# A change to a kernel

A Trainium2 kernel in raw Bass. Each change is traced through the code before it is run; then its result is given, and at the end why.

## The inputs

From the reference program:

~~~python
D_MODEL = 1024
BATCH = 1
SEQ = 256
DEPTH = 2
DEC_BATCH = 8
DEC_SEQ = 4
PAST_LEN = 1024
PAGE_SIZE = 128
HEAD_DIM = 64
N_HEADS_A = D_MODEL // (2 * HEAD_DIM)
N_HEADS_B = D_MODEL // (2 * HEAD_DIM)
W_A = N_HEADS_A * HEAD_DIM
W_B = N_HEADS_B * HEAD_DIM
MIX_WIDTH = W_A + W_B
SPLITS = (W_A, 2 * W_A, 3 * W_A, 3 * W_A + W_B, 3 * W_A + 2 * W_B)
DILATED_BRANCHES = ((128, 1), (512, 4), (2048, 16))
MAX_WINDOW = 2048
Q_BLOCK = 128
D_FF = 2816
N_EXPERTS = 8
TOP_K = 2
D_FF_EXPERT = 3584
N_DENSE = (DEPTH + 1) // 2
N_MOE = DEPTH // 2
DEEPNORM_ALPHA = (2 * DEPTH) ** 0.25
DEEPNORM_BETA = (8 * DEPTH) ** -0.25
SB_BIAS_INIT = -7.0
LN_EPS = 1e-5
RMS_EPS = 1e-6
kernel_name = 'hybrid_dilated_stickbreaking_decode_step'
~~~

The reference program's inputs, by name, type and shape:

~~~text
x_prompt: float32 [1, 256, 1024]
x_sample: float32 [8, 4, 1024]
cache_sb_k: float32 [2, 80, 128, 8, 64]
cache_sb_v: float32 [2, 80, 128, 8, 64]
cache_swa_k: float32 [2, 8, 1024, 8, 64]
cache_swa_v: float32 [2, 8, 1024, 8, 64]
page_table: int32 [8, 8]
w_in: float32 [2, 1024, 3072]
sb_bias: float32 [2, 8]
g_mix_a: float32 [2, 512]
g_mix_b: float32 [2, 512]
w_o: float32 [2, 1024, 1024]
ln_mix_g: float32 [2, 1024]
ln_mix_b: float32 [2, 1024]
ln_ffn_g: float32 [2, 1024]
ln_ffn_b: float32 [2, 1024]
w_gate: float32 [1, 1024, 2816]
w_up: float32 [1, 1024, 2816]
w_down: float32 [1, 2816, 1024]
w_router: float32 [1, 1024, 8]
we_gate: float32 [1, 8, 1024, 3584]
we_up: float32 [1, 8, 1024, 3584]
we_down: float32 [1, 8, 3584, 1024]
~~~

## The kernel

This version passes the check below. Parts that the changes do not touch are left out, as marked.

~~~python
from contextlib import ExitStack
import numpy as np
import concourse.bass as bass
from concourse import mybir
F32 = mybir.dt.float32
I32 = mybir.dt.int32
ALU = mybir.AluOpType
ACT = mybir.ActivationFunctionType
AX = mybir.AxisListType.X
P = 128
D = 1024
KD = D // P
SEQ, NS, DEC = 256, 8, 4
LAYERS = 2
HEADS, HD = 8, 64
HP = HEADS // 2
WID = HEADS * HD
PAST, PAGE = 1024, 128
PAGES = PAST // PAGE
SAMPLE = NS * DEC
ROWS = (P, P, SAMPLE)
T = len(ROWS)
TOK = SEQ + SAMPLE
FF, FFE, EXPERTS = 2816, 3584, 8
CH = 512
FPC = CH // P
SLOT = KD * CH
NSLOT = 7
# ... lines 29 to 36 stand in the diff
SPARSE = 512
SWA_TILES = 5
SWA_KEYS = SWA_TILES * P
KTILES = PAGES + SWA_TILES
GSEQ = P // SAMPLE
GROUPS = NS // GSEQ
SCALE = HD ** -0.5
ALPHA = (2 * LAYERS) ** 0.25
LN_EPS, RMS_EPS = 1e-5, 1e-6
BIG = 1e34
NEG = -1e30
BRANCHES = ((128, 1), (512, 4), (2048, 16))
def position_tables():
    def ln_count(dist):
        n = sum((dist % d == 0) & (dist <= w) for w, d in BRANCHES)
        return np.where((dist >= 0) & (n > 0), np.log(np.maximum(n, 1)), NEG)
    q, k = np.arange(P)[:, None], np.arange(P)[None, :]
    dist = np.concatenate([q - k, q - k + P, q - k], 1)
    slopes = 2.0 ** (-8.0 * np.arange(1, HEADS + 1) / HEADS)
    col = np.arange(SWA_KEYS)
    dense = SPARSE + (SWA_TILES - 1) * (col % P) + col // P
    s = col - (PAST - SPARSE)
    row = np.where(s < 0, dense, 16 * (s % 32) + s // 32)
    far = PAST + np.arange(DEC)[:, None] - row[None, :]
    past = -slopes[:, None, None] * far[None] + ln_count(far)[None]
    i, seq, owner, j = (a.reshape(s) for a, s in ((np.arange(DEC), (DEC, 1, 1, 1)), (np.arange(NS), (1, NS, 1, 1)),
                                                 (np.arange(NS), (1, 1, NS, 1)), (np.arange(DEC), (1, 1, 1, DEC))))
    own = np.where(seq == owner, ln_count(i - j), NEG)
    new_a = -slopes[:, None, None, None, None] * (i - j)[None] + own[None]
    new_b = np.broadcast_to(np.where((seq == owner) & (j < i), 0.0, NEG), new_a.shape)
    r = np.arange(P)
    head, of_group, query = 2 * (r // SAMPLE) + r % 8 // DEC, r % SAMPLE // 8, r % DEC
# ... lines 69 to 73 left out
    tabs = {
# ... lines 75 to 86 left out
        "block_pos": np.broadcast_to(np.array([pos for pos, _ in BLOCK_LIST])[None, :, None], (P, BLOCKS, EXPERTS)),
        "block_first": np.broadcast_to(np.array([BT * k for _, k in BLOCK_LIST])[None, :, None], (P, BLOCKS, EXPERTS)),
        "spill_number": np.broadcast_to(np.arange(SPILL)[None, :, None], (P, SPILL, EXPERTS)),
        "pos_number": np.broadcast_to(np.arange(EXPERTS)[None, :, None], (P, EXPERTS, EXPERTS)),
        "cap_number": np.broadcast_to(np.array(CAP)[None, :, None], (P, EXPERTS, EXPERTS)),
# ... lines 92 to 110 left out
DENSE_CHUNKS = [(c, min(FPC, FF // P - FPC * c)) for c in range(-(-FF // CH))]
DENSE_F = FF // P
DOWN_WHOLE = len(DENSE_CHUNKS) - 2
# ... lines 114 to 119 left out
SAMPLE_UNIT = PROJ_STEPS.index(("sample", None))
PROJ_COPIES = PROJ_UNITS + len(KV_CHUNKS) - 1
WO_UNITS = 2 * (T - 1) + 1
def last_use(c):
    return max([x + 1 for x, step in enumerate(PROJ_STEPS) if step[0] == c] + [SAMPLE_UNIT + 1] * (c in KV_CHUNKS))
# ... lines 125 to 136 left out
def attention_order():
    steps, turned = [], None
    for phase in range(4):
        g = phase % GROUPS
        for n in range(NU):
            if phase == 1 and n == NU - 3:
                steps += [("turn", 0, 0), ("turn", 0, 1)]
# ... lines 144 to 147 left out
            for kind in ("probs", "score"):
                heads = [h for h, at in enumerate(HEAD_PLACES[kind]) if at == (phase, n)]
# ... lines 150 to 153 left out
                steps.append(("weigh", phase - 1))
        if phase < 2:
            steps += [("new_keys", g), ("take_scores", g)]
        else:
            if phase == 2:
                steps += [("turn", 1, 0), ("turn", 1, 1)]
            steps.append(("select", g))
    return steps + [("sum", turned)]
ORDER = attention_order()
def before(kind, step):
    return sum(x[0] == kind for x in ORDER[:ORDER.index(step)])
HEAD_ORDER = [(1, h) for h in range(HEADS)] + [(0, h) for h in range(HEADS)]
UNITS_OF = {"key": 4, "probs": 1}
UNIT_AT, ATT_UNITS = {}, 0
for _step in ORDER:
    UNIT_AT[_step] = ATT_UNITS
    ATT_UNITS += 2 + _step[2] if _step[0] == "turn" else UNITS_OF.get(_step[0], 0)
TP_BANK = {}
for _step in ORDER:
    for _x in range(2 + _step[2] if _step[0] == "turn" else UNITS_OF.get(_step[0], 0)):
        _u = UNIT_AT[_step] + _x
        _k = sum(y[0] == "key" for y in ORDER[:ORDER.index(_step)])
        TP_BANK[_u] = (0, 1, 7)[(4 * _k + _x) % 3] if _step[0] == "key" else None
for _u in range(ATT_UNITS):
    if TP_BANK[_u] is None:
        TP_BANK[_u] = next(b for b in (0, 1) if b != TP_BANK.get(_u - 1))
SCORES = GROUPS * (NU + 1)
OUTS = 4 * GROUPS
LOADS_OF = [{"far": DEC, "near": 1, "half": PAGES // 2}[x[0]] for _ in range(GROUPS) for x in KEY_UNITS]
LOADS_OF += [PAGES // 2 if m else DEC if c == SWA_TILES - 1 else 1 for _ in range(GROUPS) for m, c in VALUE_UNITS]
def unit_landed(L, n):
# ... lines 185 to 191 stand in the diff
    return [c for c in (2 * p, 2 * p + 1) if c < MOE_CHUNKS]
def scattered(steps):
    out, ready, fresh = [], [], []
    for step in steps:
        out.append(step)
        if step[0] in ("G", "U", "D"):
            out += ready[:1]
            ready = ready[1:] + fresh
            fresh = []
        if step[0] == "D" and MOE_STEPS[step[1]][2] == STAGES - 1:
            fresh = [("scatter", step[2], t) for t in range(T)]
    return out + ready + fresh
# ... lines 204 to 225 stand in the diff
            steps.append(("G", at, b))
            if x == 0:
                steps += after_first[at]
        for x, b in enumerate(mine):
            steps.append(("U", at, b))
            if x:
                steps.append(("T", at, mine[x - 1]))
        steps += mid[at]
        for x, b in enumerate(mine):
            if x == max(0, len(mine) - 2):
                steps.append(("T", at, mine[-1]))
            steps.append(("D", at, b))
        steps += end[at]
    return scattered(steps)
MOE_ORDER = expert_order()
def numbered(kinds, sizes=None):
    at, n = {}, 0
    for step in MOE_ORDER:
        if step[0] in kinds:
            at[step] = n
            n += (sizes or {}).get(step[0], 1)
    return at, n
GU_AT, GU_ALL = numbered("GU")
G_AT, G_ALL = numbered("G")
D_AT, D_ALL = numbered("D")
PAIR_BANK = {"T": 1, "gather": 2, "turn": 1, "scatter": 2}
PB_AT, PB_ALL = numbered(PAIR_BANK, PAIR_BANK)
PB_ACT, PB_ACT_ALL = numbered(("T", "gather", "turn"), PAIR_BANK)
ADD_AT, ADD_ALL = numbered(("scatter",), PAIR_BANK)
PB_FREED = {}
# ... lines 256 to 262 stand in the diff
LOADS = [(at, what, c) for at, (_, _, p) in enumerate(MOE_STEPS) for what in "gud" for c in chunks_of(p)]
STEP_LOADS = 3 * MOE_CHUNKS
LOAD_AT = {x: n for n, x in enumerate(LOADS)}
SPILL_LOADS = [(p, what, c) for p in range(STAGES) for what in "gud" for c in chunks_of(p)]
def hybrid_decode_step(nc, ins, outs):
    y_p, y_s, sbk_p, sbv_p, sbk_s, sbv_s, swk_p, swv_p, swk_s, swv_s = outs
    ctx = ExitStack()
    with ctx:
        def sb(name, shape, dt=F32):
            return ctx.enter_context(nc.sbuf_tensor(name, shape, dt))
        def sem(name):
            return ctx.enter_context(nc.semaphore(name))
        ring = sb("ring", [P, NSLOT * SLOT])
        xT = sb("xT", [P, KD * TOK])
        x_tok = sb("x_tok", [P, T, D])
        kv_or_h = sb("kv_or_h", [P, DENSE_F * TOK])
        q_or_o = sb("q_or_o", [P, KD * TOK])
        k_or_ln = sb("k_or_ln", [P, KD * TOK])
        o_or_acc = sb("o_or_acc", [P, T, D])
        prompt_tab = sb("prompt_tab", [P, 3, 3 * P])
        past_bias = sb("past_bias", [P, SWA_KEYS])
        new_bias = sb("new_bias", [P, 2, GROUPS, SAMPLE])
        ident = sb("ident", [P, P])
        sb_probT = sb("sb_probT", [P, GSEQ, PAGES + 1, SAMPLE])
        swa_probT = sb("swa_probT", [P, GSEQ, SWA_TILES + 1, SAMPLE])
        own_head = sb("own_head", [P, HEADS])
        token_of = sb("token_of", [P, GROUPS, SAMPLE])
        g_mix = sb("g_mix", [P, LAYERS, KD])
        sb_bias = sb("sb_bias", [P, LAYERS, HEADS])
        row_head = sb("row_head", [P, HEADS])
        sb_bias_rows = sb("sb_bias_rows", [P, LAYERS])
        stats = sb("stats", [P, 2, 8])
# ... lines 295 to 300 left out
        def bank(b, n=1):
            return psum[:, b * CH:(b + n) * CH]
# ... lines 303 to 307 left out
        ln_gb = k_or_ln[:, 0:2 * D].rearrange("p (a d) -> p a d", a=2)
# ... lines 309 to 312 left out
        for L in range(LAYERS):
            half_slot, stage_slot, work_slot = (ring[:, x * SLOT:(x + 1) * SLOT] for x in WORK_SLOTS[L])
            places = [ring[:, x * SLOT + h * SLOT // 2:x * SLOT + (h + 1) * SLOT // 2]
# ... lines 316 to 321 left out
            att.append(dict(
                units=[x.rearrange("p (a b) -> p a b", b=WID) for x in places],
# ... lines 324 to 332 left out
        XG = FPC * 2 * BT
        xg = [kv_or_h[:, a * XG:(a + 1) * XG].rearrange("p (j h s) -> p j h s", j=FPC, h=2) for a in range(8)]
        hidT = [kv_or_h[:, (8 + a) * XG:(9 + a) * XG].rearrange("p (j h s) -> p j h s", j=FPC, h=2) for a in range(3)]
        pick = kv_or_h[:, 11 * XG:11 * XG + T * P].rearrange("p (t s) -> p t s", t=T)
# ... lines 337 to 339 left out
        y_sb = [q_or_o[:, 2 * CH:3 * CH], q_or_o[:, 3 * CH:4 * CH], extra[:, 0:CH]]
        probs_sb, probs_swa = (x[:, :, :, :].rearrange("p s a b -> p (s a b)") for x in (sb_probT, swa_probT))
        pickT = [x[:, a * TOK:(a + 1) * TOK] for x, n in ((probs_sb, 4), (probs_swa, 2), (past_bias, 2)) for a in range(n)]
# ... lines 343 to 390 left out
        pick_ready = sem("pick_ready")
        e_gu, e_exp, e_used, e_down = sem("expert_gate_up"), sem("expert_exp"), sem("expert_used"), sem("expert_down")
        pb_full, pb_act, y_copied, added = sem("pair_banks_full"), sem("pair_banks_copied"), sem("y_copied"), sem("scatter_added")
# ... lines 394 to 422 left out
        for L in range(LAYERS):
# ... lines 424 to 431 left out
            if L == 0:
                n = 0
                wg, wu = (ins[w][0].rearrange("(k p) f -> p k f", p=P) for w in ("w_gate", "w_up"))
                for c, m in DENSE_CHUNKS:
                    for b, w in enumerate((wg, wu)):
# ... lines 437 to 454 left out
        moe_end = [moe_base[s] + len(range(CYCLE[1].index(s), len(LOADS), NSLOT)) for s in range(NSLOT)]
        def spill_loaded(eng, p, what, c, i):
            n = SPILL_LOADS.index((p, what, c))
# ... lines 458 to 464 left out
        def projection_used(L, slot):
            c = PROJ_SLOTS[L].index(slot)
# ... lines 467 to 471 left out
        def load_pages(eng, L, dst, name, loaded, numbers):
            cache = ins[name][L].rearrange("b n h d -> b n (h d)")
            for j, page in enumerate(numbers):
# ... lines 475 to 498 left out
        def _(sp):
# ... lines 500 to 513 left out
            names = {key: n for n, (key, *_) in enumerate(stream)}
# ... lines 515 to 517 left out
            for a, name in enumerate(("distance", "ln_branches", "strict_mask")):
# ... lines 519 to 526 left out
            for L in range(LAYERS):
# ... lines 528 to 532 left out
                for n in range(2 * NU):
# ... lines 534 to 536 left out
                    if what[0] == "half":
                        first = PAGES * (GSEQ * g + what[1]) + PAGES // 2 * what[2]
                        numbers = page_numbers(sp, range(first, first + PAGES // 2)) if g else held[first:first + PAGES // 2]
# ... lines 540 to 569 left out
                for a, name in enumerate(("ln_mix_g", "ln_mix_b")):
                    sp.dma_start(ln_gb[:, a, :], ins[name][L].partition_broadcast(P)).then_inc(ln_in, 16)
                if L == 0:
                    first = names[L, "g", 0]
                    for n in range(first, names[L, "d", 0]):
                        load(n)
                    sp.wait_ge(ln_done, 2 * T * L + T)
                    for a, name in enumerate(("ln_ffn_g", "ln_ffn_b")):
# ... lines 578 to 580 left out
            def weights_of(what, c, e):
                if what == "d":
                    return wed[bass.ds(e, 1), :, FPC * c:FPC * (c + 1), :].rearrange("o p k f -> (o p) k f")
                return we["gu".index(what)][bass.ds(e, 1), :, :, c * CH:(c + 1) * CH].rearrange("o p k f -> (o p) k f")
            def expert_load(n, e):
                at, what, c = LOADS[n]
# ... lines 587 to 589 left out
                else:
                    before_at, before_what, _ = LOADS[n - NSLOT]
                    last = blocks_of(MOE_STEPS[before_at][1])[-1]
                    if before_what == "d":
                        sp.wait_ge(e_down, D_AT["D", before_at, last] + 1)
                    else:
                        sp.wait_ge(e_gu, GU_AT["GU"["gu".index(before_what)], before_at, last] + 1)
                sp.dma_start(slot_view(s, FPC if what == "d" else KD), weights_of(what, c, e)).then_inc(w_loaded[s], 16)
            def spill_load(n, e, i):
                p, what, c = SPILL_LOADS[n]
                s = ring_slot(n)
                if n >= NSLOT:
                    q, before_what, _ = SPILL_LOADS[n - NSLOT]
                    if before_what == "d":
                        sp.wait_ge(o_down, STAGES * i + (q + 1))
                    else:
                        sp.wait_ge(o_gu, 2 * STAGES * i + (2 * q + 1 + "gu".index(before_what)))
                sp.dma_start(slot_view(s, FPC if what == "d" else KD), weights_of(what, c, e)).then_inc(w_loaded[s], 16)
            sp.wait_ge(masked, 2 * HEADS * LAYERS)
            for dst, name in ((earlier, "earlier"), (ones, "ones"), (slot_number, "slot_number"),
                              (descending, "descending"), (is_token, "is_token"), (key_base, "key_base"),
                              (block_pos, "block_pos"), (block_first, "block_first"), (spill_number, "spill_number"),
                              (pos_number, "pos_number"), (cap_number, "cap_number"), (expert_number, "expert_number")):
                sp.dma_start(dst, ins[name]).then_inc(router_in, 16)
            sp.dma_start(w_router, ins["w_router"][0].rearrange("(k p) e -> p k e", p=P)).then_inc(router_in, 16)
            def planned(at):
                return sp.value_load(plan[0:1, at:at + 1] if isinstance(at, int) else plan[0:1, bass.ds(at, 1)],
                                     min_val=0, max_val=EXPERTS - 1)
            first = next(n for n, (at, _, _) in enumerate(LOADS) if at == 1)
            for n in range(first):
                expert_load(n, 0)
            sp.wait_ge(ln_done, 2 * T + T)
# ... lines 622 to 631 stand in the diff
            with sp.Fori(0, SPILL) as i:
                with sp.If(i < count):
                    e = planned(i + (1 + EXPERTS))
                    sp.wait_ge(o_added, 6 * i + 6)
                    for n in range(len(SPILL_LOADS)):
                        spill_load(n, e, i)
            for t, dst in enumerate((y_p[0, 0:P, :], y_p[0, P:SEQ, :], y_s.rearrange("b t d -> (b t) d"))):
                sp.wait_ge(ln_done, 2 * T * LAYERS - T + t + 1)
                sp.dma_start(dst, x_tok[0:ROWS[t], t, :]).then_inc(stored_y, 16)
            sp.wait_ge(stored_y, 16 * T)
        @block.gpsimd
        def _(pool):
            copies = [(src[L].rearrange("b n h d -> b (n h d)"), dst[L].rearrange("b n h d -> b (n h d)"), b)
                      for L in range(LAYERS)
                      for src, dst in ((ins["cache_swa_k"], swk_s), (ins["cache_swa_v"], swv_s)) for b in range(NS)]
            def shift(done, value):
                src, dst, b = copies.pop(0)
                n = (PAST - DEC) * WID
                pool.wait_ge(done, value)
                pool.dma_start(dst[b, 0:n].rearrange("(a c) -> a c", a=240),
                               src[b, DEC * WID:PAST * WID].rearrange("(a c) -> a c", a=240)).then_inc(shifted, 16)
            for L in range(LAYERS):
                pool.wait_ge(proj_free, PROJ_COPIES * (L + 1))
                if L == 0:
                    pool.wait_ge(tables_in, 16 * 11)
                for g, (prompt, sample) in enumerate(((swk_p, None), (swv_p, None), (sbk_p, sbk_s), (sbv_p, sbv_s))):
                    for t in range(2):
                        pool.dma_start(prompt[L, 0, t * P:(t + 1) * P].rearrange("t h d -> t (h d)"), kv[:, t, g, :])\
                            .then_inc(stored_kv, 16)
                    if sample is not None:
                        pool.dma_start(sample[L].rearrange("b t h d -> (b t) (h d)"), kv[0:SAMPLE, 2, g, :])\
                            .then_inc(stored_kv, 16)
                for w, out in enumerate((swk_s, swv_s)):
# ... lines 665 to 679 left out
        def _(pe):
# ... lines 681 to 686 left out
            def token_to_feature(u, src):
                for t, ready in enumerate(src):
# ... lines 689 to 697 left out
            for L in range(LAYERS):
                pe.wait_ge(tp_free, tp_at[L, "k"])
                for unit, (c, n) in enumerate(PROJ_STEPS, PROJ_UNITS * L):
# ... lines 701 to 733 left out
                def head_scores(n):
# ... lines 735 to 737 left out
                    bank6_free(n, before("sum", ("score", n)))
# ... lines 739 to 747 left out
                def head_sum(n):
                    m, h = HEAD_ORDER[n]
                    pe.wait_ge(tp_free, units + UNIT_AT["probs", n] + 1)
                    bank6_free(before("score", ("sum", n)), n)
# ... lines 752 to 794 left out
                def turn(g, m):
                    u = units + UNIT_AT["turn", g, m]
# ... lines 797 to 806 left out
                def value_unit(g, n):
                    m, c = VALUE_UNITS[n]
                    pT, tiles, vnew = (sb_probT, PAGES, kv[0:SAMPLE, 2, 3, :]) if m else (swa_probT, SWA_TILES, kv[0:SAMPLE, 2, 1, :])
                    if c == 0:
                        pe.wait_ge(tp_free, units + UNIT_AT["turn", g, m] + 2 + m)
# ... lines 812 to 834 left out
                for step in ORDER:
# ... lines 836 to 846 left out
                    elif step[0] == "turn":
                        turn(step[1], step[2])
# ... lines 849 to 857 left out
                for t in range(T - 1):
                    for c, w in enumerate(w_o):
# ... lines 860 to 863 left out
                for k in range(KD // 2):
                    for c, w in enumerate(w_o):
# ... lines 866 to 874 left out
                if L == 0:
                    for c, m in DENSE_CHUNKS:
                        wg, wu = arrived(pe, (L, "g", c)), arrived(pe, (L, "u", c))
                        for j in range(m):
# ... lines 879 to 881 left out
                            for a, w in enumerate((wg, wu)):
# ... lines 883 to 909 left out
                    rest = [(c, m, arrived(pe, (L, "d", c))) for c, m in DENSE_CHUNKS[DOWN_WHOLE:]]
                    for t in range(T):
                        for c, m, w in rest:
# ... lines 913 to 936 left out
            def gather_rows(b):
                for t in range(T):
                    for h in range(2):
                        last = pe.matmul(b[BT * h:BT * h + BT, :], pick[0:ROWS[t], t, 0:BT],
                                         x_tok[0:ROWS[t], t, h * CH:(h + 1) * CH], start=t == 0, stop=t == T - 1)
                return last
            def turn_pick(b):
                for t in range(T):
                    last = pe.transpose(b[:, t * P:t * P + ROWS[t]], pick[0:ROWS[t], t, :], ident[0:ROWS[t], 0:ROWS[t]])
                return last
            def turn_tiles(b, src, n):
                for j in range(n):
                    last = pe.transpose(b[:, j * P:(j + 1) * P], src[:, j * P:(j + 1) * P], ident[:, :])
                return last
            def gate_or_up(b, x, w):
                width = CH if len(w) == 2 else CH // 2
                for k in range(KD):
                    for h in range(2):
                        moving = w[h][:, k, :] if len(w) == 2 else w[0][:, k, h * width:(h + 1) * width]
                        last = pe.matmul(b[BT * h:BT * h + BT, 0:width], x[:, k % FPC, k // FPC, :], moving,
                                         start=k == 0, stop=k == KD - 1)
                return last
            def down_rows(b, hT_of, w, first, final):
                per = FPC * len(w) // 2
                for half in range(2):
                    for j in range(per):
                        f = w[half][:, j, :] if len(w) == 2 else w[0][:, per * half + j, :]
                        for h in range(2):
                            last = pe.matmul(b[BT * h:BT * h + BT, :], hT_of[:, j, half, :], f[:, h * CH:(h + 1) * CH],
                                             start=first and half == 0 and j == 0, stop=final and half == 1 and j == per - 1)
                return last
            def scatter_rows(b, pT, y, t, h):
                rows = slice(BT * h, BT * h + BT)
                return pe.matmul(b[0:ROWS[t], :], pT[rows, t * P:t * P + ROWS[t]], y[rows, :], start=True, stop=True)
# ... lines 971 to 977 stand in the diff
                    pe.wait_ge(pb_act, PB_ACT["gather", step[1]] + 1)
                    turn_tiles(pair_bank(PB_AT[step]), xstage, FPC).then_inc(pb_full, 1)
                elif step[0] in "GU":
                    _, at, b = step
                    _, pos, p = MOE_STEPS[at]
                    q = GU_AT[step]
                    if p == 0:
                        pe.wait_ge(pb_act, PB_ACT["turn", b] + 1)
                    if q >= 2:
                        pe.wait_ge(e_used, q - 1)
                    w = [expert_loaded(pe, at, "gu"["GU".index(step[0])], c) for c in chunks_of(p)]
                    gate_or_up(bank(4 + q % 2), xg[b % 8], w).then_inc(e_gu, 1)
                elif step[0] == "T":
                    _, at, b = step
                    pe.wait_ge(e_used, GU_AT["U", at, b] + 1)
                    turn_tiles(pair_bank(PB_AT[step]), hid[WHICH[b]], FPC * len(chunks_of(MOE_STEPS[at][2])) // 2)\
                        .then_inc(pb_full, 1)
                elif step[0] == "D":
                    _, at, b = step
                    p = MOE_STEPS[at][2]
# ... lines 998 to 1014 stand in the diff
            count = pe.value_load(plan[0:1, 0:1], min_val=0, max_val=SPILL)
            with pe.Fori(0, SPILL) as i:
                with pe.If(i < count):
                    copies = FPC - 1 + STAGES
                    pe.wait_ge(o_pick, i + 1)
                    pe.wait_ge(o_added, 6 * i + 6)
                    gather_rows(bank(6)).then_inc(o_full, 1)
                    turn_pick(bank(7)).then_inc(o_full, 1)
                    pe.wait_ge(o_copied2, copies * i + 2)
                    turn_tiles(bank(6), xstage, FPC).then_inc(o_full, 1)
                    for p in range(STAGES):
                        pe.wait_ge(o_copied2, copies * i + (3 + p))
                        gate_or_up(bank(4), xg[0], [spill_loaded(pe, p, "g", c, i) for c in chunks_of(p)]).then_inc(o_gu, 1)
                        gate_or_up(bank(5), xg[0], [spill_loaded(pe, p, "u", c, i) for c in chunks_of(p)]).then_inc(o_gu, 1)
                        pe.wait_ge(o_used, 2 * STAGES * i + (2 * p + 2))
                        turn_tiles(bank(6), hid[0], FPC * len(chunks_of(p)) // 2).then_inc(o_full, 1)
                        pe.wait_ge(o_copied2, copies * i + (4 + p))
                        down_rows(bank(0), hidT[0], [spill_loaded(pe, p, "d", c, i) for c in chunks_of(p)],
                                  p == 0, p == STAGES - 1).then_inc(o_down, 1)
                    pe.wait_ge(o_y, i + 1)
                    for t in range(T):
                        for h in range(2):
                            scatter_rows(bank((6, 4, 1)[t] + h), pickT[0], y_sb[0], t, h).then_inc(o_scat, 1)
        @block.scalar
        def _(act):
            st = Steps(act, act_step)
            def copy_unit(u, dst, src):
                act.wait_ge(tp_full, u + 1)
                act.copy(dst, src(tp(u))).then_inc(tp_free, 1)
            def to_feature(u, dst, gains=None):
                for t in range(T):
                    r = ROWS[t]
                    for g in range(2):
# ... lines 1048 to 1051 left out
                        if gains is None:
                            act.copy(out, src).then_inc(tp_free, 1)
# ... lines 1054 to 1058 left out
            for L in range(LAYERS):
# ... lines 1060 to 1068 left out
                def head_exponentials(n):
# ... lines 1070 to 1072 left out
                    if m == 0:
                        for q, cols in enumerate((slice(0, P), slice(P, 3 * P))):
# ... lines 1075 to 1079 left out
                def weight_tiles(pT, first, n):
                    return pT[:, :, first:first + n, :].rearrange("p s j (a x) -> p s (j a) x", a=HP)\
# ... lines 1082 to 1094 left out
                for step in ORDER:
# ... lines 1096 to 1113 left out
                    elif step[0] == "turn":
# ... lines 1115 to 1121 left out
                        else:
# ... lines 1123 to 1125 left out
                            act.copy(weight_tiles(swa_probT, 4, 1), of_rows(b[:, 0:P]))
                            act.copy(weight_tiles(swa_probT[0:SAMPLE], 5, 1), of_rows(b[0:SAMPLE, P:2 * P])).then_inc(tp_free, 1)
# ... lines 1128 to 1153 left out
                    to_feature(tp_at[L, "ffn"], xTv)
            act.wait_ge(logits_copied, 1)
            act.activation(vals[:, :, 3:4], vals[:, :, 2:3], ACT.Exp).then_inc(gate_exped, 1)
            def columns(p):
                return CH if len(chunks_of(p)) == 2 else CH // 2
            def flat(x):
                return x.rearrange("p j h s -> p (j h s)")
            for step in MOE_ORDER:
                if step[0] == "gather":
                    u, b = PB_AT[step], step[1]
                    act.wait_ge(pb_full, u + 1)
                    act.copy(xstage, bank(6 + u % 2)).then_inc(pb_act, 1)
                    act.wait_ge(pb_full, u + 2)
                    act.copy(pickT[b % 8], bank(6 + (u + 1) % 2)[:, 0:TOK]).then_inc(pb_act, 1)
                elif step[0] == "turn":
                    u = PB_AT[step]
                    act.wait_ge(pb_full, u + 1)
                    act.copy(flat(xg[step[1] % 8]), bank(6 + u % 2)).then_inc(pb_act, 1)
                elif step[0] == "G":
                    q, g = GU_AT[step], G_AT[step]
                    n = columns(MOE_STEPS[step[1]][2])
                    act.wait_ge(e_gu, q + 1)
                    if g >= 2:
                        act.wait_ge(e_used, GU_AT[next(x for x in G_AT if G_AT[x] == g - 2)] + 1)
                    act.activation(gate_r[g % 2][:, 0:n], bank(4 + q % 2)[:, 0:n], ACT.Exp, scale=-1.0).then_inc(e_exp, 1)
                elif step[0] == "T":
                    u, n, x = PB_AT[step], columns(MOE_STEPS[step[1]][2]), WHICH[step[2]]
                    last = last_before(MOE_ORDER, step, lambda y: y[0] == "D" and WHICH[y[2]] == x)
                    if last is not None:
                        act.wait_ge(e_down, D_AT[last] + 1)
                    act.wait_ge(pb_full, u + 1)
                    act.copy(flat(hidT[x])[:, 0:n], bank(6 + u % 2)[:, 0:n]).then_inc(pb_act, 1)
# ... lines 1186 to 1194 stand in the diff
                with act.If(i < count):
                    full = FPC - 1 + STAGES
                    act.wait_ge(o_full, full * i + 1)
                    act.copy(xstage, bank(6)).then_inc(o_copied2, 1)
                    act.wait_ge(o_full, full * i + 2)
                    act.copy(pickT[0], bank(7)[:, 0:TOK]).then_inc(o_copied2, 1)
                    act.wait_ge(o_full, full * i + 3)
                    act.copy(flat(xg[0]), bank(6)).then_inc(o_copied2, 1)
                    for p in range(STAGES):
                        n = columns(p)
                        act.wait_ge(o_gu, 2 * STAGES * i + (2 * p + 1))
                        act.activation(gate_r[0][:, 0:n], bank(4)[:, 0:n], ACT.Exp, scale=-1.0).then_inc(o_exp, 1)
                        act.wait_ge(o_full, full * i + (4 + p))
                        act.copy(flat(hidT[0])[:, 0:n], bank(6)[:, 0:n]).then_inc(o_copied2, 1)
                    act.wait_ge(o_down, STAGES * i + STAGES)
                    act.copy(y_sb[0], bank(0)).then_inc(o_y, 1)
            for t in range(T):
                act.wait_ge(var_ready, 3 * T + t + 1)
                act.activation(norm[0:ROWS[t], t, 23:24], norm[0:ROWS[t], t, 22:23], ACT.Sqrt).then_inc(ln_root, 1)
        @block.vector
        def _(v):
            st = Steps(v, dve_step)
            def add_quarters(h, done):
                x = x_tok[0:SAMPLE, T - 1, h * CH:(h + 1) * CH]
                st.did(v.scalar_tensor_tensor(x, x, ALPHA, bank(6)[quarter(h, 0), :], ALU.mult, ALU.add))
                v.tensor_tensor(x, x, bank(6)[quarter(h, 1), :], ALU.add).then_inc(done, 1)
            def layer_norm(t, base, gb_in, st):
                r = ROWS[t]
                x = x_tok[0:r, t, :]
                n = norm[0:r, t, :]
                for h in range(2):
                    st.did(v.bn_stats(n[:, 6 + 6 * h:12 + 6 * h], x[:, h * CH:(h + 1) * CH]))
# ... lines 1227 to 1233 left out
            for L in range(LAYERS):
                for unit, (c, n) in enumerate(PROJ_STEPS, PROJ_UNITS * L):
# ... lines 1236 to 1240 left out
                    elif c in KV_CHUNKS:
                        v.tensor_copy(kv[:, n, KV_CHUNKS.index(c), :], b).then_inc(proj_free, 1)
# ... lines 1243 to 1432 left out
            def make_pick(rank, done, steps):
                for t in range(T):
                    last = v.tensor_scalar(pick[0:ROWS[t], t, :], slot_number[0:ROWS[t], :], rank(t), None, ALU.is_equal)
# ... lines 1436 to 1442 left out
            for n, hot in enumerate((hot1, hot2)):
# ... lines 1444 to 1464 left out
            make_pick(lambda t: ranks[0:ROWS[t], t, 0:1], pick_ready, st)
            def each(x, n):
                return x.unsqueeze(1).to_broadcast([P, n, EXPERTS])
            tokens, key, pos, cap, extra_blocks, upto, first = (per_expert[:, a, :] for a in range(7))
# ... lines 1469 to 1471 left out
            st.did(v.reduce_sum(pos.unsqueeze(2), square, AX))
            st.did(v.tensor_tensor(at_pos, pos_number, each(pos, EXPERTS), ALU.is_equal))
# ... lines 1474 to 1476 left out
            st.did(v.reduce_sum(cap.unsqueeze(2), square.rearrange("p q e -> p e q"), AX))
            st.did(v.tensor_scalar(extra_blocks, tokens, 0.0, None, ALU.is_gt))
            for p in range(1, -(-TOK // BT)):
                st.did(v.scalar_tensor_tensor(extra_blocks, tokens, float(BT * p), extra_blocks, ALU.is_gt, ALU.add))
            st.did(v.tensor_tensor(extra_blocks, extra_blocks, cap, ALU.subtract))
            st.did(v.tensor_scalar(extra_blocks, extra_blocks, 0.0, None, ALU.max))
            st.did(v.tensor_scalar(first, extra_blocks, 0.0, None, ALU.mult))
            st.did(v.tensor_tensor_scan(upto, extra_blocks, first, 0.0, ALU.add, ALU.add))
            st.did(v.tensor_tensor(first, upto, extra_blocks, ALU.subtract))
            spill_of, spill_first, spill_wide = (x[:, BLOCKS:NI, :] for x in (of_item, first_rank, wide))
            st.did(v.tensor_tensor(spill_first, spill_number, each(first, SPILL), ALU.subtract))
            st.did(v.tensor_tensor(spill_of, spill_first, each(extra_blocks, SPILL), ALU.is_lt))
            st.did(v.tensor_scalar(spill_wide, spill_first, 0.0, None, ALU.is_ge))
            st.did(v.tensor_tensor(spill_of, spill_of, spill_wide, ALU.mult))
            st.did(v.tensor_tensor(spill_wide, spill_of, expert_number[:, 0:SPILL, :], ALU.mult))
            st.did(v.reduce_sum(plan_f[:, 1 + EXPERTS:1 + EXPERTS + SPILL].unsqueeze(2), spill_wide, AX))
            st.did(v.tensor_copy(plan_f[:, 0:1], upto[:, EXPERTS - 1:EXPERTS]))
            v.tensor_copy(plan[0:1, :], plan_f[0:1, :]).then_inc(plan_ready, 1)
            st.did(v.tensor_tensor(spill_first, spill_first, each(cap, SPILL), ALU.add))
            st.did(v.tensor_scalar(spill_first, spill_first, float(BT), None, ALU.mult))
            st.did(v.tensor_copy(first_rank[:, 0:BLOCKS, :], block_first))
            st.did(v.tensor_tensor(of_item[:, 0:BLOCKS, :], block_pos, each(pos, BLOCKS), ALU.is_equal))
            for t in range(T):
                st.did(v.tensor_tensor(wide, each(ranks[:, t, :], NI), first_rank, ALU.subtract))
                st.did(v.tensor_tensor(wide, wide, of_item, ALU.mult))
                st.did(v.reduce_sum(rank_of[:, t, :].unsqueeze(2), wide, AX))
                st.did(v.tensor_tensor(wide, each(gates[:, t, :], NI), of_item, ALU.mult))
                st.did(v.reduce_sum(gate_of[:, t, :].unsqueeze(2), wide, AX))
            def swish(r, b, dst, steps):
                steps.did(v.tensor_scalar(r, r, BIG, 1.0, ALU.min, ALU.add))
                steps.did(v.reciprocal(r, r))
                return v.tensor_tensor(dst, r, b, ALU.mult)
# ... lines 1509 to 1517 stand in the diff
                    n, q, g, x = columns(MOE_STEPS[at][2]), GU_AT[step], G_AT[step], WHICH[b]
                    last = last_before(MOE_ORDER, step, lambda y: y[0] == "T" and WHICH[y[2]] == x)
                    if last is not None:
                        v.wait_ge(pb_full, PB_AT[last] + 1)
                    v.wait_ge(e_exp, g + 1)
                    swish(gate_r[g % 2][:, 0:n], bank(4 + q % 2)[:, 0:n], hid[x][:, 0:n], st).then_inc(e_used, 1)
                elif step[0] == "U":
                    _, at, b = step
                    n, q, x = columns(MOE_STEPS[at][2]), GU_AT[step], WHICH[b]
                    v.wait_ge(e_gu, q + 1)
                    v.wait_ge(e_used, q)
                    v.tensor_tensor(hid[x][:, 0:n], hid[x][:, 0:n], bank(4 + q % 2)[:, 0:n], ALU.mult).then_inc(e_used, 1)
                elif step[0] == "scatter":
                    _, b, t = step
                    for h in range(2):
                        n, u = ADD_AT[step] + h, PB_AT[step] + h
                        if n >= 6:
                            v.wait_ge(added, n - 5)
                        v.wait_ge(pb_full, u + 1)
                        acc = o_or_acc[0:ROWS[t], t, h * CH:(h + 1) * CH]
                        v.scalar_tensor_tensor(acc, bank(6 + u % 2)[0:ROWS[t], :], gate_of[0:ROWS[t], t, b:b + 1],
                                               acc, ALU.mult, ALU.add).then_inc(added, 1)
            v.wait_ge(added, ADD_ALL)
            K = 2 + 2 * STAGES
            entry = st.n
            v.wait_ge(plan_ready, 1)
            count = v.value_load(plan[0:1, 0:1], min_val=0, max_val=SPILL)
            with v.Fori(0, SPILL) as i:
                with v.If(i < count):
                    st.base, st.n = K * i, entry
                    v.wait_ge(o_added, 6 * i + 6)
                    make_pick(lambda t: rank_of[0:ROWS[t], t, :][:, bass.ds(i + BLOCKS, 1)], o_pick, st)
                    for p in range(STAGES):
                        n = columns(p)
                        v.wait_ge(o_exp, STAGES * i + (p + 1))
                        swish(gate_r[0][:, 0:n], bank(4)[:, 0:n], hid[0][:, 0:n], st).then_inc(o_used, 1)
                        v.wait_ge(o_gu, 2 * STAGES * i + (2 * p + 2))
                        v.wait_ge(o_used, 2 * STAGES * i + (2 * p + 1))
# ... lines 1556 to 1573 left out
def kernel(**inputs):
# ... lines 1575 to 1589 left out
    outs = [nc.dram_tensor(f"out_{i}", shape, _mybir.dt.float32, kind="ExternalOutput").ap()
            for i, shape in enumerate(_OUTS)]
# ... lines 1592 to 1594 left out
~~~

## The check

Each version is built for the chip and then run in the instruction-level simulator with its race detector on. The run must end, and the outputs must be finite and agree with the reference within bounds. A version can fail by a data race, a semaphore race, a deadlock, NaN or inf, wrong values, a read of memory that it has not written, or a refusal by the build. The simulator fills memory that was never written with NaN and refuses most reads of bytes that still belong to an earlier tile.

## Change 1, to the kernel above

~~~diff
--- before.py
+++ after.py
@@ -29,8 +29,8 @@
 TOP_K = 2
 BT = 64
 CAP = (2, 3, 2, 1, 1, 1, 1, 1)
-PAIRS = ((0, 7), (1, 6), (2, 5), (3, 4))
-BLOCK_LIST = [(pos, k) for pair in PAIRS for pos in pair for k in range(CAP[pos])]
+SETS = ((0, 7), (1, 6, 3), (2, 5, 4))
+BLOCK_LIST = [(pos, k) for some in SETS for pos in some for k in range(CAP[pos])]
 BLOCKS = len(BLOCK_LIST)
 SPILL = 5
 NI = BLOCKS + SPILL
@@ -185,7 +185,11 @@
     same = range(2 * NU) if n < 2 * NU else range(2 * NU, UNITS)
     return 16 * sum(LOADS_OF[x] * (L + (x <= n)) for x in same if x % POSITIONS == n % POSITIONS)
 STAGES = -(-MOE_CHUNKS // 2)
-MOE_STEPS = [(pair, pos, p) for pair in PAIRS for p in range(STAGES) for pos in pair]
+def interleaved(heavy, *lights):
+    rest = [(pos, p) for pos in lights for p in range(STAGES)]
+    n = len(lights)
+    return [x for p in range(STAGES) for x in [(heavy, p)] + rest[n * p:n * p + n]]
+MOE_STEPS = [(some, *x) for some in SETS for x in interleaved(*some)]
 def blocks_of(pos):
     return [b for b, (q, _) in enumerate(BLOCK_LIST) if q == pos]
 def chunks_of(p):
@@ -204,22 +208,24 @@
 def expert_order():
     n = len(MOE_STEPS)
     after_first, mid, end = ([[] for _ in range(n + 2)] for _ in range(3))
-    early = blocks_of(PAIRS[0][0])
+    early = blocks_of(SETS[0][0])
     steps = [("pick", early[0]), ("gather", early[0]), ("turn", early[0])]
     for b in early[1:]:
         after_first[0] += [("pick", b), ("gather", b), ("turn", b)]
-    for b in blocks_of(PAIRS[0][1]):
+    for b in blocks_of(SETS[0][1]):
         after_first[0] += [("pick", b)]
         mid[0] += [("gather", b)]
         end[0] += [("turn", b)]
-    per = 2 * STAGES
-    for i, (heavy, light) in enumerate(PAIRS):
+    for i, some in enumerate(SETS):
+        first = MOE_STEPS.index((some, some[0], 0))
+        places = [(first + 5, b) for pos in some[2:] for b in blocks_of(pos)]
         if i:
-            for k, b in enumerate(blocks_of(heavy) + blocks_of(light)):
-                at = per * (i - 1) + 2 + k
-                after_first[at] += [("pick", b)]
-                mid[at] += [("gather", b)]
-                end[at] += [("turn", b)]
+            before = MOE_STEPS.index((SETS[i - 1], SETS[i - 1][0], 0))
+            places += [(before + 2 + k, b) for k, b in enumerate(blocks_of(some[0]) + blocks_of(some[1]))]
+        for at, b in places:
+            after_first[at] += [("pick", b)]
+            mid[at] += [("gather", b)]
+            end[at] += [("turn", b)]
     for at, (_, pos, p) in enumerate(MOE_STEPS):
         mine = blocks_of(pos)
         for x, b in enumerate(mine):
@@ -256,7 +262,11 @@
 for _step, _u in PB_AT.items():
     for _x in range(PAIR_BANK[_step[0]]):
         PB_FREED[_u + _x] = ("added", ADD_AT[_step] + _x + 1) if _step[0] == "scatter" else ("act", PB_ACT[_step] + _x + 1)
-Y_BANK = {b: 3 if pos == pair[1] else k for pair in PAIRS for pos in pair for k, b in enumerate(blocks_of(pos))}
+Y_BANK = {b: 3 if pos in some[1:] else k for some in SETS for pos in some for k, b in enumerate(blocks_of(pos))}
+FINISHED = [x[2] for x in MOE_ORDER if x[0] == "D" and MOE_STEPS[x[1]][2] == STAGES - 1]
+Y_AT = {b: n for n, b in enumerate(FINISHED)}
+PICKED = [x[1] for x in MOE_ORDER if x[0] == "pick"]
+PICK_AT = {b: n for n, b in enumerate(PICKED)}
 WHICH = {b: k for b, (_, k) in enumerate(BLOCK_LIST)}
 def last_before(order, step, same):
     return next((x for x in reversed(order[:order.index(step)]) if same(x)), None)
@@ -622,10 +632,10 @@
             for a, name in enumerate(("ln_ffn_g", "ln_ffn_b")):
                 sp.dma_start(ln_gb[:, a, :], ins[name][1].partition_broadcast(P)).then_inc(ln_in, 16)
             sp.wait_ge(plan_ready, 1)
-            for pair in PAIRS:
-                e = {pos: planned(1 + pos) if pos else 0 for pos in pair}
+            for some in SETS:
+                e = {pos: planned(1 + pos) if pos else 0 for pos in some}
                 for n in range(first, len(LOADS)):
-                    if MOE_STEPS[LOADS[n][0]][0] == pair:
+                    if MOE_STEPS[LOADS[n][0]][0] == some:
                         expert_load(n, e[MOE_STEPS[LOADS[n][0]][1]])
             sp.wait_ge(e_down, D_ALL)
             count = sp.value_load(plan[0:1, 0:1], min_val=0, max_val=SPILL)
@@ -971,7 +981,7 @@
             for step in MOE_ORDER:
                 if step[0] == "gather":
                     u = PB_AT[step]
-                    pe.wait_ge(pick_ready, step[1] + 1)
+                    pe.wait_ge(pick_ready, PICK_AT[step[1]] + 1)
                     gather_rows(pair_bank(u)).then_inc(pb_full, 1)
                     turn_pick(pair_bank(u + 1)).then_inc(pb_full, 1)
                 elif step[0] == "turn":
@@ -998,17 +1008,17 @@
                     pe.wait_ge(pb_act, PB_ACT["T", at, b] + 1)
                     there = [x for x in range(b) if Y_BANK[x] == Y_BANK[b]]
                     if p == 0 and there:
-                        pe.wait_ge(y_copied, there[-1] + 1)
+                        pe.wait_ge(y_copied, max(Y_AT[x] for x in there) + 1)
                     w = [expert_loaded(pe, at, "d", c) for c in chunks_of(p)]
                     down_rows(bank(Y_BANK[b]), hidT[WHICH[b]], w, p == 0, p == STAGES - 1).then_inc(e_down, 1)
                 elif step[0] == "scatter":
                     _, b, t = step
                     u = PB_AT[step]
                     pe.wait_ge(pb_act, PB_ACT["gather", b] + 2)
-                    pe.wait_ge(y_copied, b + 1)
+                    pe.wait_ge(y_copied, Y_AT[b] + 1)
                     out = [pair_bank(u + h) for h in range(2)]
                     for h in range(2):
-                        scatter_rows(out[h], pickT[b % 8], y_sb[b % 3], t, h).then_inc(pb_full, 1)
+                        scatter_rows(out[h], pickT[b % 8], y_sb[Y_AT[b] % 3], t, h).then_inc(pb_full, 1)
             pe.wait_ge(plan_ready, 1)
             pe.wait_ge(added, ADD_ALL)
             pe.wait_ge(pb_act, PB_ACT_ALL)
@@ -1186,9 +1196,9 @@
                 elif step[0] == "D" and MOE_STEPS[step[1]][2] == STAGES - 1:
                     b = step[2]
                     act.wait_ge(e_down, D_AT[step] + 1)
-                    if b >= 3:
-                        act.wait_ge(pb_full, PB_AT["scatter", b - 3, T - 1] + 2)
-                    act.copy(y_sb[b % 3], bank(Y_BANK[b])).then_inc(y_copied, 1)
+                    if Y_AT[b] >= 3:
+                        act.wait_ge(pb_full, PB_AT["scatter", FINISHED[Y_AT[b] - 3], T - 1] + 2)
+                    act.copy(y_sb[Y_AT[b] % 3], bank(Y_BANK[b])).then_inc(y_copied, 1)
             act.wait_ge(plan_ready, 1)
             count = act.value_load(plan[0:1, 0:1], min_val=0, max_val=SPILL)
             with act.Fori(0, SPILL) as i:
@@ -1509,9 +1519,9 @@
             def columns(p):
                 return CH if len(chunks_of(p)) == 2 else CH // 2
             for step in MOE_ORDER:
-                if step[0] == "pick" and step[1]:
+                if step[0] == "pick" and PICK_AT[step[1]]:
                     b = step[1]
-                    v.wait_ge(pb_full, PB_AT["gather", b - 1] + 2)
+                    v.wait_ge(pb_full, PB_AT["gather", PICKED[PICK_AT[b] - 1]] + 2)
                     make_pick(lambda t: rank_of[0:ROWS[t], t, b:b + 1], pick_ready, st)
                 elif step[0] == "G":
                     _, at, b = step
~~~

### Trace

1. The diff, hunk by hunk.
 - `SETS` replaces `PAIRS`; `BLOCK_LIST` is reordered, and the tables `block_pos` and `block_first` are built from it.
 - `interleaved` makes a new `MOE_STEPS`, which numbers the ring loads.
 - `expert_order` moves pick, gather and turn to new places.
 - `Y_BANK` (PSUM banks 0 to 3) is rebuilt; `FINISHED`, `Y_AT`, `PICKED`, `PICK_AT` are new.
 - SP's loads run per set, with two or three `planned` values.
 - PE waits on `pick_ready` and `y_copied` by rank; `y_sb` is indexed by `Y_AT`.
 - ACT's copy into `y_sb` waits on the scatter three finishes back.
 - DVE's pick waits on the gather of the pick before it.

2. The lists by hand. `CAP = (2,3,2,1,1,1,1,1)` gives blocks 0,1 (pos 0), 2 (pos 7), 3,4,5 (pos 1), 6 (pos 6), 7 (pos 3), 8,9 (pos 2), 10 (pos 5), 11 (pos 4). That is 12, as before. `MOE_CHUNKS` is 3584/512 = 7, so `STAGES` is 4. Steps 0-7 alternate 0 and 7. Steps 8-19: 1p0, 6p0, 6p1, 1p1, 6p2, 6p3, 1p2, 3p0, 3p1, 1p3, 3p2, 3p3. Steps 20-31 have the same shape with 2, 5, 4. Each expert gets p = 0..3 once and in order. `block_pos`, `rank_of` and `gate_of` are all indexed by the same block number, and pick 0 still uses `ranks[..., 0:1]` for position 0, so table and order agree.

3. Do two blocks share a gather place? Set 1: `first` = 8 gives (13, b7), and `before` = 0 gives (2,b3), (3,b4), (4,b5), (5,b6). Set 2: `first` = 20 gives (25, b11), and `before` = 8 gives (10,b8), (11,b9), (12,b10). All places differ. This matters because a second pick in one `after_first` would make DVE wait on a gather that sits in `mid`, behind T steps needing later DVE work. Step 0 is safe: pick 1, gather 1, turn 1 precede pick 2. So `PICKED` = 0,1,2,3,4,5,6,8,9,10,7,11.

4. Pick counts. The gather of b8 waits `PICK_AT[8] + 1` = 8; b7's waits 11; b11's waits 12. The single `pick` buffer is rewritten after `PB_AT["gather", PICKED[PICK_AT[b] - 1]] + 2`. For b7 that is b10's gather and transpose, issued in step 12, ahead of step 13. With the old `b - 1` it would have named b6, too early; the new line has the right one.

5. Turned before used? b7: turn at the end of 13, first G at 15. b11: 25 against 27. b8, b9, b10: 10, 11, 12 against 20 and 21. PE also waits `PB_ACT["turn", b] + 1`. Every gap is positive.

6. Slots `xg[b % 8]` and `pickT[b % 8]`. b8 takes slot 0 at step 10; b0's G and U end in step 6. Its scatters: D of b1 moves them to `ready`; G, U, D of step 7 emit all three, and b1's and b2's six go out in step 8 (nine G/U/D). b9 and b10 follow at 11 and 12. b11 takes slot 3 at step 25; b3's G and U end in step 17 and its scatters in step 18. ACT's copies wait `pb_full` of the turn or gather, which PE issues after those readers; the Trainium skill's TensorE page states that matmuls start and complete in program order, so that count covers the earlier reads.

7. Finishing order: steps 6 (b0,b1), 7 (b2), 13 (b6), 17 (b3,b4,b5), 19 (b7), 25 (b10), 29 (b8,b9), 31 (b11). `FINISHED` = 0,1,2,6,3,4,5,7,10,8,9,11, matching the order in which ACT increments `y_copied`.

8. Can the `y_sb` wait point forward and hang? This is the one ACT wait on a scatter. Finish 3 (b6) waits for b0, gone by step 7. Finishes 4, 5, 6 (b3,b4,b5) wait for b1, b2, b6; b6's scatters go out in step 14. Finish 7 (b7, D in step 19) waits for b3: one scatter follows D of b5, two follow G and U of step 18. Finish 8 (b10, step 25) waits for b4. Finishes 9, 10, 11 wait for b5, b7, b10; b10's scatters leave in step 26. Each lies earlier in `MOE_ORDER`. The scatter reads `y_sb[Y_AT[b] % 3]`, the slot that the copy wrote, and the wait `+ 2` covers both halves of the last t.

9. Bank reuse. Bank 3 holds b2 (steps 1-7), b6 (9-13), b7 (15-19), b10 (21-25), b11 (27-31): disjoint. The p = 0 waits: b6 `there` = [2], count 3; b7 [2,6], max(2,3)+1 = 4; b10 [2,6,7], 8; b11 [2,6,7,10], 9. Banks 0 and 1: b3 waits 1, b4 waits 2, b8 waits 5, b9 waits 6. Bank 2 has only b5. A group therefore starts only after ACT has copied the last one out; two blocks' open `first_mm` groups never share a bank.

10. Two light steps in a row share `WHICH` 0 (6p0, 6p1). DVE's write of `hid[0]` waits `PB_AT[last] + 1` of step 9's T; ACT's write of `hidT[0]` waits step 9's D. Both come from `last_before`, so the order does not matter. Banks 4 and 5 go by `e_used >= q - 1`, likewise by rank.

11. Ring loads. 21 loads per expert, 168 in all, unchanged. Sets are contiguous in `LOADS`, so SP's filter keeps order. A load waits on load n - 7; a step has at most 6 loads, so that is an earlier step, consumed by PE before it needs this one. `planned` is called 1+3+3 = 7 times, against 1+2+2+2 = 7. `ring_slot`, `expert_loaded` and `pair_bank` are left out; their printed indices `LOAD_AT` and `PB_AT` are ranks in the new order.

12. Names. `before` inside `expert_order` is local and the function of that name is not called there. `MOE_ORDER` exists before `FINISHED`. The adds keep t = 0,1,2 together per block, so `added >= n - 5` still names the same half. The spill loop starts after `added >= ADD_ALL` on PE and DVE; ACT's spill copies wait on PE. Whether a left-out line still names `PAIRS` cannot be seen.

13. Weighing. Every printed wait points back in `MOE_ORDER` and its count matches the new rank. The riskiest access is the `y_sb` rewrite in completion order, closed by `act.wait_ge(pb_full, PB_AT["scatter", FINISHED[Y_AT[b] - 3], T - 1] + 2)`. The forecast is a pass.

Verdict before the run: it passes the check (chance of passing: 92 in 100).

### Result

The version passed the check. It also gave the right result on a Trainium2 chip.

## Why change 1 passed

A near version deadlocked:

~~~text
DeadlockException: Deadlock detected!
simulate(): machine quiescent with 10 timeline(s) still parked — deadlock:
  Core 0: PE waits for DVE, DVE waits for PE.
  The program has branches, so an instruction said to be still to come may never run.
  Core 0: PE is stuck at I-9162 (EventSemaphore, just before kernel.py:946): pick_ready (Sem174) is 7 and must be >= 9. DVE I-14699 (TensorScalarPtr, kernel.py:1441) would add 1, but comes 2 instructions after I-14697, where DVE is stuck; 4 more instructions would add to it.
[cut]
~~~

From that version to this one (the hunks that bear on the fault; 3 others are left out):

~~~diff
--- before.py
+++ after.py
@@ -264,4 +264,8 @@
         PB_FREED[_u + _x] = ("added", ADD_AT[_step] + _x + 1) if _step[0] == "scatter" else ("act", PB_ACT[_step] + _x + 1)
 Y_BANK = {b: 3 if pos in some[1:] else k for some in SETS for pos in some for k, b in enumerate(blocks_of(pos))}
+FINISHED = [x[2] for x in MOE_ORDER if x[0] == "D" and MOE_STEPS[x[1]][2] == STAGES - 1]
+Y_AT = {b: n for n, b in enumerate(FINISHED)}
+PICKED = [x[1] for x in MOE_ORDER if x[0] == "pick"]
+PICK_AT = {b: n for n, b in enumerate(PICKED)}
 WHICH = {b: k for b, (_, k) in enumerate(BLOCK_LIST)}
 def last_before(order, step, same):
@@ -978,5 +982,5 @@
                 if step[0] == "gather":
                     u = PB_AT[step]
-                    pe.wait_ge(pick_ready, step[1] + 1)
+                    pe.wait_ge(pick_ready, PICK_AT[step[1]] + 1)
                     gather_rows(pair_bank(u)).then_inc(pb_full, 1)
                     turn_pick(pair_bank(u + 1)).then_inc(pb_full, 1)
@@ -1516,7 +1520,7 @@
                 return CH if len(chunks_of(p)) == 2 else CH // 2
             for step in MOE_ORDER:
-                if step[0] == "pick" and step[1]:
+                if step[0] == "pick" and PICK_AT[step[1]]:
                     b = step[1]
-                    v.wait_ge(pb_full, PB_AT["gather", b - 1] + 2)
+                    v.wait_ge(pb_full, PB_AT["gather", PICKED[PICK_AT[b] - 1]] + 2)
                     make_pick(lambda t: rank_of[0:ROWS[t], t, b:b + 1], pick_ready, st)
                 elif step[0] == "G":
~~~

The pass rests on counting picks by their place in `MOE_ORDER`. The new `SETS` delay b7: its pick and gather sit at place 13, after b8, b9 and b10 at 10, 11 and 12, so `PICKED` is 0, 1, 2, 3, 4, 5, 6, 8, 9, 10, 7, 11. A block number is then no longer the number of increments before it.

`pe.wait_ge(pick_ready, PICK_AT[step[1]] + 1)` asks 8 for b8, its true rank. `PB_AT["gather", PICKED[PICK_AT[b] - 1]] + 2` makes DVE's pick of b8 wait for b6's gather, already issued.

The near version's `step[1] + 1` asks 9 for b8, while picks 0 to 6 have given 7: the message's "is 7 and must be >= 9". Its DVE line `PB_AT["gather", b - 1] + 2` names b7's gather, which PE issues only after b8's. That is likely the wait at I-14697; the message names no semaphore there. The pending add is b8's pick, and the "4 more instructions" match b9, b10, b7 and b11. Correcting only DVE's line would give 8, still short of 9 (not run).

The deciding rule comes from the code: where each step adds 1 and waits for the consumer of the step before it, as the picks do, a cumulative count must be the rank in issue order.

The trace in hindsight. The forecast was right. Steps 3 and 4 decided it: the pick order, the counts 8, 11 and 12, and the predecessor's gather all recount correctly. Step 4 tested the old `b - 1` only for b7, where it is too early, and missed b8, where it points forward and hangs.

Step 1 is false in "with two or three `planned` values": position 0 takes none, so the sets take one, three and three, as step 11 counts. Step 3's reason is too general: a T step stands before `mid` only where the position has two or three blocks; in a one-block step T follows `mid`. Its finding that all places differ stands. In step 6, b3's scatters do end in step 18, though the t = 0 scatter already follows D of b5 in step 17, as step 8 says.

Step 13 called `y_sb` the riskiest access; the shown run stops at the picks. Step 11 leaned on left-out `ring_slot`, `expert_loaded` and `pair_bank`, and step 12 left open a remaining `PAIRS`; the pass and the correct chip result close these for the tested inputs.

To carry over. When a reordering takes blocks out of numeric order, recount each cumulative semaphore wait by rank in the issued list, and check that a wait on "the previous" block names the one issued before it.
